# Rescheduling the YOCO trunk kernel: first-norm sums on the Vector engine, new PSUM bank maps for the V and K projections, earlier output-slab splits, reordered head epilogue

A Trainium2 kernel in raw Bass, reviewed for correctness before it was run.

## The reference

~~~python
import math
import jax, jax.numpy as jnp
from jax import lax
import numpy as np
D_MODEL = 1024
BATCH = 1
SEQ = 512
DEPTH = 2
N_A = DEPTH // 2
N_B = DEPTH - N_A
CONV_WIDTH = 3
N_HEADS = 8
HEAD_DIM = 64
V_DIM = 2 * HEAD_DIM
D_FF = 4 * D_MODEL
Q_BLOCK = 128
EPS = 1e-6
NEG_INF = -1e30
kernel_name = "yoco_shortconv_diffattn_trunk"
def rms_norm(x, g):
    xf = x.astype(jnp.float32)
    y = xf * lax.rsqrt(jnp.mean(xf * xf, axis=-1, keepdims=True) + EPS)
    return (y * g.astype(jnp.float32)).astype(x.dtype)
def lambda_init_fn(layer_idx):
    return 0.8 - 0.6 * math.exp(-0.3 * layer_idx)
def short_conv_mixer(h, w_in, conv_w, w_out):
    bcv = h @ w_in
    b_gate, c_gate, v = jnp.split(bcv, 3, axis=-1)
    u = c_gate * v
    u = lax.conv_general_dilated(
        u, conv_w[:, None, :].astype(u.dtype),
        window_strides=(1,), padding=[(CONV_WIDTH - 1, 0)],
        dimension_numbers=("NWC", "WIO", "NWC"),
        feature_group_count=D_MODEL)
    return (b_gate * u) @ w_out
def squared_relu_mlp(h, w_up, w_down):
    a = jax.nn.relu(h @ w_up)
    return (a * a) @ w_down
def shared_kv(x, kv_norm, w_kv, k_norm):
    b, s, _ = x.shape
    kv = rms_norm(x, kv_norm) @ w_kv
    k = kv[..., :N_HEADS * 2 * HEAD_DIM].reshape(b, s, N_HEADS, 2, HEAD_DIM)
    k = rms_norm(k, k_norm)
    v = kv[..., N_HEADS * 2 * HEAD_DIM:].reshape(b, s, N_HEADS, V_DIM)
    return k, v
def diff_attention(h, k, v, w_q, q_norm, lq1, lk1, lq2, lk2, sub_norm, w_o, lam_init):
    b, s, _ = h.shape
    q = (h @ w_q).reshape(b, s, N_HEADS, 2, HEAD_DIM)
    q = rms_norm(q, q_norm)
    lam = (jnp.exp(jnp.sum(lq1.astype(jnp.float32) * lk1.astype(jnp.float32)))
           - jnp.exp(jnp.sum(lq2.astype(jnp.float32) * lk2.astype(jnp.float32)))
           + lam_init)
    scale = HEAD_DIM ** -0.5
    outs = []
    for i in range(s // Q_BLOCK):
        q_end = (i + 1) * Q_BLOCK
        qb = q[:, i * Q_BLOCK:q_end]
        kb = k[:, :q_end]
        vb = v[:, :q_end]
        sc = jnp.einsum('bqhcd,bkhcd->bhcqk', qb, kb,
                        preferred_element_type=jnp.float32) * scale
        q_pos = i * Q_BLOCK + jnp.arange(Q_BLOCK)
        k_pos = jnp.arange(q_end)
        causal = k_pos[None, :] <= q_pos[:, None]
        p = jax.nn.softmax(jnp.where(causal, sc, NEG_INF), axis=-1)
        a = p[:, :, 0] - lam * p[:, :, 1]
        outs.append(jnp.einsum('bhqk,bkhe->bqhe', a.astype(vb.dtype), vb))
    o = jnp.concatenate(outs, axis=1)
    o = rms_norm(o, sub_norm) * (1.0 - lam_init)
    return o.reshape(b, s, N_HEADS * V_DIM) @ w_o
def setup_inputs(seed: int = 0) -> dict:
    key = jax.random.key(seed)
    ks = jax.random.split(key, 24)
    f32 = jnp.float32
    def nrm(k, shape, scale):
        return jax.random.normal(k, shape, f32) * scale
    def gain(k, shape):
        return 1.0 + 0.02 * jax.random.normal(k, shape, f32)
    D = D_MODEL
    return {
        "x": jax.random.normal(ks[0], (BATCH, SEQ, D), f32),
        "a_norm": gain(ks[1], (N_A, D)),
        "a_w_in": nrm(ks[2], (N_A, D, 3 * D), D ** -0.5),
        "a_conv": nrm(ks[3], (N_A, CONV_WIDTH, D), CONV_WIDTH ** -0.5),
        "a_w_out": nrm(ks[4], (N_A, D, D), D ** -0.5),
        "kv_norm": gain(ks[5], (D,)),
        "w_kv": nrm(ks[6], (D, N_HEADS * 2 * HEAD_DIM + N_HEADS * V_DIM), D ** -0.5),
        "k_norm": gain(ks[7], (HEAD_DIM,)),
        "b_norm": gain(ks[8], (N_B, D)),
        "w_q": nrm(ks[9], (N_B, D, N_HEADS * 2 * HEAD_DIM), D ** -0.5),
        "q_norm": gain(ks[10], (N_B, HEAD_DIM)),
        "lam_q1": nrm(ks[11], (N_B, HEAD_DIM), 0.1),
        "lam_k1": nrm(ks[12], (N_B, HEAD_DIM), 0.1),
        "lam_q2": nrm(ks[13], (N_B, HEAD_DIM), 0.1),
        "lam_k2": nrm(ks[14], (N_B, HEAD_DIM), 0.1),
        "sub_norm": gain(ks[15], (N_B, V_DIM)),
        "w_o": nrm(ks[16], (N_B, N_HEADS * V_DIM, D), (N_HEADS * V_DIM) ** -0.5),
        "mlp_norm": gain(ks[17], (DEPTH, D)),
        "w_up": nrm(ks[18], (DEPTH, D, D_FF), D ** -0.5),
        "w_down": nrm(ks[19], (DEPTH, D_FF, D), D_FF ** -0.5),
    }
def reference(x, a_norm, a_w_in, a_conv, a_w_out, kv_norm, w_kv, k_norm,
              b_norm, w_q, q_norm, lam_q1, lam_k1, lam_q2, lam_k2, sub_norm,
              w_o, mlp_norm, w_up, w_down):
    k_sh = None
    v_sh = None
    for l in range(DEPTH):
        if l < N_A:
            x = x + short_conv_mixer(rms_norm(x, a_norm[l]), a_w_in[l],
                                     a_conv[l], a_w_out[l])
        else:
            j = l - N_A
            x = x + diff_attention(rms_norm(x, b_norm[j]), k_sh, v_sh, w_q[j],
                                   q_norm[j], lam_q1[j], lam_k1[j], lam_q2[j],
                                   lam_k2[j], sub_norm[j], w_o[j],
                                   lambda_init_fn(l))
        x = x + squared_relu_mlp(rms_norm(x, mlp_norm[l]), w_up[l], w_down[l])
        if l == N_A - 1:
            k_sh, v_sh = shared_kv(x, kv_norm, w_kv, k_norm)
    return x
_drawn_inputs = setup_inputs
def setup_inputs(seed=0):
    import zlib
    import numpy as np
    out = dict(_drawn_inputs(seed))
    spreads = {}
    factors = {'kv_norm': 6.849,
     'k_norm': 8.0,
     'b_norm': 8.0,
     'q_norm': 8.0,
     'lam_k1': 3.357,
     'lam_q2': 3.85,
     'lam_k2': 5.641,
     'sub_norm': 8.0,
     'mlp_norm': 2.83}
    for name, (base, spread) in spreads.items():
        noise = np.random.default_rng([zlib.crc32(name.encode()), seed]).standard_normal(out[name].shape)
        drawn = base * np.exp(spread * noise) if base else spread * noise
        out[name] = __import__('jax').numpy.asarray(drawn.astype(out[name].dtype))
    for name, factor in factors.items():
        out[name] = (out[name] * factor).astype(out[name].dtype)
    return out
~~~

## The kernel before

This version passed the check below.

Parts that the change does not touch are left out, as marked.

~~~python
import math
from contextlib import ExitStack
import concourse.bass as bass
from concourse import mybir
F32 = mybir.dt.float32
F32R = mybir.dt.float32r
BF16 = mybir.dt.bfloat16
ALU = mybir.AluOpType
ACT = mybir.ActivationFunctionType
AX_X = mybir.AxisListType.X
P = 128
T = 512
TB = T // P
D = 1024
KC = D // P
F = 4 * D
NQ = 4
H = 8
HD = 64
EPS = 1e-6
NEG = -1e30
LAM_INIT = 0.8 - 0.6 * math.exp(-0.3 * 1)
SLAB = 1024
N_PAR = 12
RAW = 2
RING = 4
AHEAD = 2
ACC = 4
BC, STAT = 6, 7
B_Q, B_AT, B_O, B_BC = 4, 5, 6, 7
HEAD_AHEAD = 2
Q_BANK = (B_AT, B_Q)
WO_BANK = (B_Q, 1, 2, 3, 0, 1, 2, 3)
N_IN, N_OUT = 24, 8
S_IN = 0
S_OUT = S_IN + N_IN
S_MLP0 = S_OUT + N_OUT
S_V = S_MLP0 + NQ * 16
S_K = S_V + 8
S_Q = S_K + 8
S_WO = S_Q + H
S_MLP1 = S_WO + 8
S_END = S_MLP1 + NQ * 16
U_IN, U_OUT, U_MLP0, U_V, U_K, U_WO, U_MLP1 = 0, 24, 32, 96, 104, 112, 120
I_A, I_Z, I_M0, I_KV, I_Q, I_O, I_M1 = range(7)
# ... lines 46 to 64 left out
def build(nc, x, a_norm, a_w_in, a_conv, a_w_out, kv_norm, w_kv, k_norm, b_norm, w_q, q_norm,
          lam_q1, lam_k1, lam_q2, lam_k2, sub_norm, w_o, mlp_norm, w_up, w_down, out):
    with ExitStack() as ctx:
        def sb(name, shape, dt=F32):
            return ctx.enter_context(nc.sbuf_tensor(name, shape, dt))
        def sem(name):
            return ctx.enter_context(nc.semaphore(name))
# ... lines 72 to 107 left out
        ps = ctx.enter_context(nc.psum_tensor("ps", [P, 8, T], F32))
# ... lines 109 to 193 left out
        def _(sp):
            def load(n, src, off=0):
                if n >= RAW:
                    sp.wait_ge(s_wlo, off + n - RAW + 1)
                dst = w_raw[:, n % RAW, :].rearrange("p (k c) -> p k c", k=src.shape[1])
                sp.dma_start(dst, src).then_inc(s_raw[n % RAW], 16)
            def small(dst, src):
                sp.dma_start(dst, src).then_inc(s_par, 16)
            def cols(w, c):
                return w[:, :, c * P:(c + 1) * P]
            for t in range(TB):
                sp.dma_start(x_tok[:, t, :], x_d[:, t, :]).then_inc(s_x[t], 16)
            for j in range(KC):
                for i, part in enumerate((1, 2, 0)):
                    load(S_IN + 3 * j + i, cols(win_d, part * KC + j))
                if j == 2:
                    with nc.allow_non_contiguous_dma(reason="gains: one float a feature"):
                        small(gains[:, g_m0:g_m1 + 1, :], mlp_norm.rearrange("l (k p) -> p l k", p=P))
                        small(gains[:, g_kv, :], kv_norm.rearrange("(k p) -> p k", p=P))
                        small(gains[:, g_b, :], b_norm.rearrange("l (k p) -> p (l k)", p=P))
                if j == 4:
                    with nc.allow_non_contiguous_dma(reason="gains: one float a feature"):
                        for c in range(2):
                            small(hg[c * HD:(c + 1) * HD, 0:1], q_norm.rearrange("l d -> d l"))
                            small(hg[c * HD:(c + 1) * HD, 1:2], k_norm.rearrange("(d o) -> d o", o=1))
                        small(hg[:, 2:3], sub_norm.rearrange("l d -> d l"))
                if j == 6:
                    for i, v in enumerate((lam_q1, lam_k1, lam_q2, lam_k2)):
# ... lines 222 to 241 left out
            for m in range(KC):
                sp.wait_ge(s_fc, m + 1)
                sp.dma_start(out_d[:, :, m * P:(m + 1) * P],
                             kv[:, m, :].rearrange("p (t c) -> p t c", t=TB)).then_inc(s_out, 16)
            sp.wait_ge(s_out, 16 * KC)
        @block.gpsimd
        def _(pool):
            nc.gpsimd.memset(ident[:], 0.0).then_inc(s_zero, 1)
            nc.gpsimd.memset(maskb[:], 0.0).then_inc(s_zero, 1)
            pool.wait_ge(s_zero, 2)
            nc.gpsimd.affine_select(out=ident[:], in_=ident[:], compare_op=ALU.not_equal, fill=1.0, base=0,
                                    pattern=[[-1, P]], channel_multiplier=1).then_inc(s_zero, 1)
            nc.gpsimd.affine_select(out=maskb[:], in_=maskb[:], compare_op=ALU.is_ge, fill=NEG, base=0,
                                    pattern=[[-1, P]], channel_multiplier=1).then_inc(s_zero, 1)
            nc.gpsimd.memset(mhalf[:], -0.5).then_inc(s_zero, 1)
            zero = [(t, b, j) for t in (at_hi, at_lo) for b, j in ((0, 1), (1, 3))]
            def norm(i):
                if i > 0:
                    pool.wait_ge(s_nst, i)
                nc.gpsimd.memset(sqsum, 0.0).then_inc(s_zero, 1)
                pool.wait_ge(s_zero, 6 + i + (4 if i == NORM_M1 else 0))
                for m in range(KC):
                    pool.wait_ge(s_sq, 8 * i + m + 1)
                    nc.gpsimd.tensor_tensor(sqsum, sqsum, sqb[m % 2], ALU.add).then_inc(s_add, 1)
                    pool.wait_ge(s_add, 8 * i + m + 1)
                pool.wait_ge(s_nms, i + 1)
                nc.gpsimd.tensor_tensor(rcol[:, i, :], nms[:, i, :], mhalf[:, 0:TB], ALU.pow).then_inc(s_nrc, 1)
            norm(NORM_A)
            norm(NORM_M0)
            norm(NORM_B)
            def inverse_rms(i, b):
                pool.wait_ge(s_qms, i * 2 + 2)
                nc.gpsimd.tensor_tensor(qpw[:], qms[:, b, :], mhalf[:], ALU.pow).then_inc(s_qrs, 1)
                pool.wait_ge(s_qrs, i * 2 + 1)
            def k_scale(i, b, sq):
                inverse_rms(i, b)
                nc.gpsimd.tensor_tensor(sq.rearrange("p (t c d) -> p t c d", t=TB, c=2),
# ... lines 279 to 281 left out
            def make_q_scale(h, b):
                inverse_rms(h + H, b)
                nc.gpsimd.tensor_tensor(q_scale[:, b, :].rearrange("p (t c) -> p t c", c=2), qpw[:].rearrange("p (t c) -> p t c", c=2),
                                        rcol[:, NORM_B, :].unsqueeze(2).to_broadcast([P, TB, 2]), ALU.mult).then_inc(s_qrs, 1)
            def out_scale(h):
                pool.wait_ge(s_oms, h + 1)
                nc.gpsimd.tensor_tensor(ors[:], oms[:], mhalf[:], ALU.pow).then_inc(s_ors, 1)
            pool.wait_ge(s_alo, 32)
            pool.wait_ge(s_used, S_V)
            for t, b, j in zero:
                nc.gpsimd.memset(t[b][:, j, 0:P].bitcast(F32), 0.0).then_inc(s_zero, 1)
            def k_lo_part(h, b):
                pool.wait_ge(s_khi, h + 1)
                nc.gpsimd.tensor_tensor(k_lo[b], kv[:, bass.ds(h, 1), :].rearrange("p a b -> p (a b)"), k_hi[b].bitcast(F32),
                                        ALU.subtract).then_inc(s_klo, 1)
# ... lines 297 to 302 left out
            def v_split(h):
                pool.wait_ge(s_vhi, h + 1)
                nc.gpsimd.tensor_tensor(v_lo, v_all[:, :, bass.ds(h * P, P)], v_hi.bitcast(F32), ALU.subtract).then_inc(s_vlo, 1)
            def out_lo(h):
                pool.wait_ge(s_hi, h + (8 * I_O + 1))
                nc.gpsimd.tensor_tensor(h2[:, 1, bass.ds(h, 1), :].rearrange("p a b -> p (a b)"), o_sb,
                                        h2[:, 0, bass.ds(h, 1), :].rearrange("p a b -> p (a b)").bitcast(F32),
# ... lines 310 to 323 left out
        def _(pe):
            def wait_slab(n, off=0):
                pe.wait_ge(s_wlo, off + n + 1)
            def wait_acc(u, off=0):
                if u >= ACC:
                    pe.wait_ge(s_acc, off + u - ACC + 1)
            def product(bank, n, src, ks, wait_chunk=None, ks0=0, total=KC):
                s = slot(n)
                for k in ks:
                    if wait_chunk is not None:
                        wait_chunk(k)
                    for i, (w, half) in enumerate(((w_hi, 0), (w_hi, 1), (w_lo, 0))):
                        last = nc.tensor.matmul(ps[:, bank, :], w[:, s, k * P:(k + 1) * P], src(half, k),
                                                start=(k == 0 and i == 0), stop=(k == total - 1 and i == 2))
                return last
            def operand(i):
                return lambda half, k: h_of[i][:, half, k, :]
            def chunks_of(i):
                return lambda k: pe.wait_ge(s_lo, 8 * i + k + 1)
            def dense(n, u, i, first=False):
                wait_acc(u)
                wait_slab(n)
                product(u % ACC, n, operand(i), range(KC), chunks_of(i) if first else None).then_inc(s_used, 1)
            def norm_sums(i):
                pe.wait_ge(s_add, 8 * (i + 1))
                for t in range(TB):
                    last = nc.tensor.matmul(ps[:, STAT, 2 * t:2 * t + 2], sqsum[:, t * P:(t + 1) * P], ones2[:],
                                            start=True, stop=True)
                last.then_inc(s_nst, 1)
            def spread(bank, col, done, times=P):
                for t in range(TB):
                    last = nc.tensor.matmul(ps[:, bank, t * P:(t + 1) * P], col(t), ident[:], start=True, stop=True)
                last.then_inc(done, 1)
            def norm_spread(i):
                pe.wait_ge(s_nrc, i + 1)
                spread(BC, lambda t: rcol[:, i, t:t + 1].to_broadcast([P, P]), s_nbc)
            pe.wait_ge(s_zero, 5)
            pe.wait_ge(s_cst, 5)
            for t in range(TB):
# ... lines 363 to 378 left out
            def mlp(layer, base, ubase, inp, norm):
                def quarter(q, first=False, last=False):
                    for j in range(8):
                        wait_acc(ubase + j, q * 16)
                        wait_slab(base + j, q * 16)
                        product((ubase + j) % ACC, base + j, operand(inp), range(KC),
                                chunks_of(inp) if first and j == 0 else None).then_inc(s_used, 1)
                        if first and j == 0:
                            norm_sums(norm)
                        if first and j == 1:
                            norm_spread(norm)
                    for m in range(8):
# ... lines 391 to 394 left out
                        product((ubase + m) % ACC, base + 8 + m, lambda half, k: ah[:, 8 * half + k, :],
                                range(KC), act_chunk if m == 0 else None).then_inc(s_used, 1)
                        if last and layer == 1 and m >= 1:
                            final(m - 1)
# ... lines 399 to 404 left out
            def final(m):
                pe.wait_ge(s_acc, U_MLP1 + 16 * (NQ - 1) + 8 + m + 1)
                if m >= 2:
                    pe.wait_ge(s_fc, m - 1)
                for t in range(TB):
                    last = nc.tensor.transpose(ps[:, BC + m % 2, t * P:(t + 1) * P], xT[:, m, t * P:(t + 1) * P], ident[:])
                last.then_inc(s_fT, 1)
            mlp(0, S_MLP0, U_MLP0, I_M0, NORM_M0)
            for g in range(2):
                for kk in range(4):
                    n = S_V + 4 * g + kk
                    wait_slab(n)
                    s = slot(n)
                    for t in range(TB):
                        if kk == 0:
                            wait_acc(U_V + 4 * g + t)
                        for k2 in range(2):
                            k = 2 * kk + k2
                            if g == 0 and t == 0:
                                pe.wait_ge(s_lo, 8 * I_KV + k + 1)
                            for i, (half, w) in enumerate(((0, w_hi), (0, w_lo), (1, w_hi))):
                                last = nc.tensor.matmul(ps[:, (U_V + t) % ACC, :], h2[:, half, k, t * P:(t + 1) * P],
                                                        w[:, s, k2 * T:(k2 + 1) * T],
                                                        start=(k == 0 and i == 0), stop=(k == KC - 1 and i == 2))
                    last.then_inc(s_used, 1)
                    if g == 0 and kk == 0:
                        norm_sums(NORM_B)
            def head_sums(i, sq, bank, at):
                pe.wait_ge(s_qsq, i + 1)
                if not at_start(i):
                    pe.wait_ge(s_qms, i * 2)
                for t in range(TB):
                    last = nc.tensor.matmul(ps[:, bank, at + 2 * t:at + 2 * t + 2], sq[:, t * P:(t + 1) * P], comp2[:],
                                            start=True, stop=True)
                last.then_inc(s_qst, 1)
            def k_spread(i):
                pe.wait_ge(s_qrs, i * 2 + 2)
                if i > 0:
                    pe.wait_ge(s_qn, i)
                spread(BC, lambda t: sq_qk[i % 2][:, t * P:(t + 1) * P], s_qbc)
            for i in range(H + 2):
                if i < H:
                    wait_acc(U_K + i)
                bank = (U_K + i) % ACC if i < H else Q_BANK[i - H]
                if i == H:
                    pe.wait_ge(s_acc, U_K)
                wait_slab(S_K + i)
                inp = I_KV if i < H else I_Q
                product(bank, S_K + i, operand(inp), range(0, 3), chunks_of(I_Q) if i == H else None)
                if i >= 1:
                    head_sums(i - 1, sq_qk[(i - 1) % 2], STAT, 0)
                product(bank, S_K + i, operand(inp), range(3, KC), chunks_of(I_Q) if i == H else None).then_inc(s_used, 1)
                if 1 <= i <= H:
                    k_spread(i - 1)
            pe.wait_ge(s_acc, U_WO)
            def scores(h, i, b):
                if i == 0:
# ... lines 462 to 504 left out
            def project(h, b, ks):
# ... lines 506 to 509 left out
                return product(B_Q, S_Q + b, operand(I_Q), ks)
            def project_out(m, bank, ks):
                if 0 in ks:
                    wait_slab(S_WO + m)
                return product(bank, S_WO + m, operand(I_O), ks, chunks_of(I_O))
            def head(h, b, prev, nxt, far):
# ... lines 516 to 548 left out
                if far is not None:
                    project(far, b, range(6, KC)).then_inc(s_used, 1)
                elif nxt is not None:
                    project_out(0, B_Q, range(3, 4))
# ... lines 553 to 567 left out
            project_out(1, 1, range(6, 7))
            project_out(0, B_Q, range(6, 7))
            pe.wait_ge(s_on, H - 1)
            out_sums(H - 1)
            for m in range(2, ACC):
                wait_acc(U_WO + m)
                project_out(m, m, range(0, 7))
                if m == 2:
                    out_spread(H - 1)
            for m in range(ACC):
                project_out(m, WO_BANK[m], range(7, 8)).then_inc(s_used, 1)
            for m in range(ACC, KC):
                dense(S_WO + m, U_WO + m, I_O)
            mlp(1, S_MLP1, U_MLP1, I_M1, NORM_M1)
        @block.scalar
        def _(act):
            with nc.allow_non_contiguous_dma(reason="gains: one float a feature"):
                act.dma_start(gains[:, g_a, :], a_norm.rearrange("l (k p) -> p (l k)", p=P)).then_inc(s_gain_a, 16)
                act.dma_start(conv[:, :, :], a_conv.rearrange("l w (k p) -> p (l w) k", p=P)).then_inc(s_conv, 16)
            def split(n, off=0):
                act.wait_ge(s_raw[n % RAW], off * (16 // RAW) + 16 * (n // RAW + 1))
                if freed(n):
                    act.wait_ge(s_used, off + freed(n))
                nc.scalar.activation(w_hi[:, slot(n), :], w_raw[:, n % RAW, :], ACT.Copy).then_inc(s_whi, 1)
            def chunk_hi(i, m, g):
                nc.scalar.activation(h_of[i][:, 0, m, :], xT[:, m, :], ACT.Copy, scale=gains[:, g, m:m + 1]).then_inc(s_hi, 1)
            def square(i, m):
                if 8 * i + m >= 2:
                    act.wait_ge(s_add, 8 * i + m - 1)
                nc.scalar.activation(sqb[m % 2], xT[:, m, :], ACT.Square).then_inc(s_sq, 1)
            def row_scales(count):
                act.wait_ge(s_nbc, count)
                nc.scalar.activation(rB[:], ps[:, BC, :], ACT.Copy).then_inc(s_rB, 1)
            for t in range(TB):
                act.wait_ge(s_xt, 2 * t + 2)
                nc.scalar.activation(xT[:, 4:8, t * P:(t + 1) * P],
                                     ps[:, 2 * t + 1, :].rearrange("p (k q) -> p k q", k=4), ACT.Copy).then_inc(s_xa, 1)
            act.wait_ge(s_gain_a, 16)
            act.wait_ge(s_xd, TB)
            act.wait_ge(s_xa, TB)
            chunk_hi(I_A, 0, g_a)
            split(0)
            for m in range(1, KC):
                chunk_hi(I_A, m, g_a)
                if m == 5:
                    split(1)
            for m in range(KC):
                square(NORM_A, m)
            for n in range(N_IN):
                split(n + AHEAD)
                if n == 1:
                    row_scales(1)
                if n % 3 == 2:
                    j = n // 3
                    act.wait_ge(s_mix, 9 * (j + 1))
                    nc.scalar.activation(h2[:, 0, j, :], mix[5 + j % 2], ACT.Copy).then_inc(s_hi, 1)
            for m in range(KC):
                split(S_OUT + m + AHEAD)
                act.wait_ge(s_acc, U_OUT + m + 1)
                if m == 0:
                    act.wait_ge(s_par, 16 * N_PAR)
# ... lines 629 to 649 left out
            def after0(m):
                act.wait_ge(s_acc, U_MLP0 + 56 + m + 1)
                chunk_hi(I_KV, m, g_kv)
                square(NORM_B, m)
# ... lines 654 to 660 left out
            def k_hi_part(h, b):
                nc.scalar.activation(k_hi[b], kv[:, bass.ds(h, 1), :].rearrange("p a b -> p (a b)"), ACT.Copy).then_inc(s_khi, 1)
            def take_q(h, b, bank, sq):
                nc.scalar.activation(q_hi[b], ps[:, bank, :], ACT.Copy, scale=hgs[:, 0:1]).then_inc(s_qhi, 1)
                nc.scalar.activation(sq, ps[:, bank, :], ACT.Square).then_inc(s_qsq, 1)
            for i in range(H):
                split(S_K + i + AHEAD)
                act.wait_ge(s_acc, U_K + i + 1)
                if i >= 2:
                    act.wait_ge(s_qbc, i - 1)
                nc.scalar.activation(sq_qk[i % 2], raw_qk[i % 2], ACT.Square).then_inc(s_qsq, 1)
            for h in range(2):
                k_hi_part(h, h)
            for h in range(2):
                act.wait_ge(s_used, S_Q + h + 1)
                act.wait_ge(s_cst, 12)
                act.wait_ge(s_qbc, H + h - 1)
# ... lines 678 to 694 left out
            def v_split(h):
                if not at_start(h):
                    act.wait_ge(s_pv, h * 2)
                nc.scalar.activation(v_hi, v_all[:, :, bass.ds(h * P, P)], ACT.Copy).then_inc(s_vhi, 1)
            def copy_o(h):
                act.wait_ge(s_pv, h * 2 + 2)
# ... lines 701 to 703 left out
                else:
                    act.wait_ge(s_hi, h + 8 * I_O)
                    act.wait_ge(s_lo, h + 8 * I_O)
                    act.wait_ge(s_ost, h)
                nc.scalar.activation(o_sb, ps[:, B_O, :], ACT.Copy).then_inc(s_oc, 1)
                nc.scalar.activation(o_sq, ps[:, B_O, :], ACT.Square).then_inc(s_oc, 1)
            def out_hi(h):
                act.wait_ge(s_on, h + 1)
                nc.scalar.activation(h2[:, 0, bass.ds(h, 1), :].rearrange("p a b -> p (a b)"), o_sb, ACT.Copy).then_inc(s_hi, 1)
            def next_slab(h, b):
                n = S_Q + HEAD_AHEAD + 1 + b
                off = h - b
                act.wait_ge(s_raw[n % RAW], off * 8 + 16 * (n // RAW + 1))
                act.wait_ge(s_used, off + n - 1)
                nc.scalar.activation(w_hi[:, n % 2, :], w_raw[:, n % RAW, :], ACT.Copy).then_inc(s_whi, 1)
            def head(h, b, prev, nxt, far):
# ... lines 720 to 738 left out
                if far is not None:
                    act.wait_ge(s_used, far + (S_Q + 1))
                    act.wait_ge(s_qst, far + H)
                    take_q(far, b, B_Q, sq_qk[0])
                weights_hi(h, 3)
                if prev is not None:
                    out_hi(prev)
            exps(0, 0, 0)
            heads(act, head)
            copy_o(H - 1)
            out_hi(H - 1)
            for m in range(KC):
                if m < 2 or m >= ACC:
                    split(S_WO + m + (ACC if m < 2 else AHEAD))
                act.wait_ge(s_acc, U_WO + m + 1)
                chunk_hi(I_M1, m, g_m1)
                square(NORM_M1, m)
            def after1(m):
                if m >= 1:
                    copy_out(m - 1)
            def copy_out(m):
                act.wait_ge(s_fT, m + 1)
                nc.scalar.activation(kv[:, m, :], ps[:, BC + m % 2, :], ACT.Copy).then_inc(s_fc, 1)
            mlp(1, S_MLP1, U_MLP1, 3, after1)
            copy_out(KC - 1)
        @block.vector
        def _(dve):
            V = nc.vector
            mixed = [0]
            def mix_step(ins, wait=True):
                mixed[0] += 1
                ins.then_inc(s_mix, 1)
                dve.wait_ge(s_mix, mixed[0])
            def split(n, off=0):
                dve.wait_ge(s_whi, off + n + 1)
                V.tensor_tensor(w_lo[:, slot(n), :], w_raw[:, n % RAW, :], w_hi[:, slot(n), :].bitcast(F32),
                                ALU.subtract).then_inc(s_wlo, 1)
            def chunk_lo(i, m, g):
                dve.wait_ge(s_hi, 8 * i + m + 1)
                V.scalar_tensor_tensor(h_of[i][:, 1, m, :], xT[:, m, :], gains[:, g, m:m + 1],
                                       h_of[i][:, 0, m, :].bitcast(F32), ALU.mult, ALU.subtract).then_inc(s_lo, 1)
            def residual(n, bank, m, off=0):
                dve.wait_ge(s_used, off + n + 1)
                V.tensor_tensor(xT[:, m, :], ps[:, bank, :], xT[:, m, :], ALU.add).then_inc(s_acc, 1)
            def mean_squares(i):
                dve.wait_ge(s_nst, i + 1)
                V.tensor_scalar(nms[:, i, :], ps[:, STAT, 0:2 * TB].rearrange("p (t c) -> p t c", c=2)[:, :, 0], 1.0 / D, EPS,
                                ALU.mult, ALU.add).then_inc(s_nms, 1)
            V.memset(ones2[:], 1.0).then_inc(s_cst, 1)
            V.memset(comp2[:], 0.0).then_inc(s_cst, 1)
            dve.wait_ge(s_cst, 2)
            V.memset(comp2[0:HD, 0:1], 1.0).then_inc(s_cst, 1)
            V.memset(comp2[HD:P, 1:2], 1.0).then_inc(s_cst, 1)
            V.memset(mix[2][:, 0:2], 0.0).then_inc(s_mix, 1)
            mixed[0] += 1
            dve.wait_ge(s_zero, 3)
            V.tensor_copy(identb[:], ident[:]).then_inc(s_cst, 1)
            for t in range(TB):
                dve.wait_ge(s_xt, 2 * t + 1)
                V.tensor_copy(xT[:, 0:4, t * P:(t + 1) * P],
                              ps[:, 2 * t, :].rearrange("p (k q) -> p k q", k=4)).then_inc(s_xd, 1)
            dve.wait_ge(s_gain_a, 16)
            dve.wait_ge(s_xd, TB)
            dve.wait_ge(s_xa, TB)
            chunk_lo(I_A, 0, g_a)
            split(0)
            for m in range(1, KC):
                chunk_lo(I_A, m, g_a)
                if m == 5:
                    split(1)
            cr, u, t0, br = mix[0], work[:, U0:U0 + T + 2], mix[1], mix[4]
            for n in range(N_IN):
                if n == 0:
                    split(AHEAD)
                    mean_squares(NORM_A)
                    split(1 + AHEAD)
                    dve.wait_ge(s_rB, 1)
                    dve.wait_ge(s_conv, 16)
                elif n > 1:
                    split(n + AHEAD)
                j = n // 3
                acc = ps[:, (U_IN + n) % ACC, :]
                dve.wait_ge(s_used, n + 1)
                if n % 3 == 0:
                    V.tensor_tensor(cr, acc, rB[:], ALU.mult).then_inc(s_acc, 1)
                    dve.wait_ge(s_acc, n + 1)
                    mix_step(V.tensor_tensor(cr, cr, rB[:], ALU.mult))
                elif n % 3 == 1:
                    V.tensor_tensor(u[:, 2:T + 2], acc, cr, ALU.mult).then_inc(s_acc, 1)
                    dve.wait_ge(s_acc, n + 1)
                    mix_step(V.tensor_scalar(t0, u[:, 0:T], conv[:, 0, j:j + 1], None, ALU.mult))
                    mix_step(V.scalar_tensor_tensor(t0, u[:, 1:T + 1], conv[:, 1, j:j + 1], t0, ALU.mult, ALU.add))
                    mix_step(V.scalar_tensor_tensor(t0, u[:, 2:T + 2], conv[:, 2, j:j + 1], t0, ALU.mult, ALU.add))
                else:
                    V.tensor_tensor(br, acc, rB[:], ALU.mult).then_inc(s_acc, 1)
                    dve.wait_ge(s_acc, n + 1)
                    if j >= 2:
                        dve.wait_ge(s_hi, 8 * I_Z + j - 1)
# ... lines 837 to 840 left out
                    dve.wait_ge(s_hi, 8 * I_Z + j + 1)
                    V.tensor_tensor(h2[:, 1, j, :], z, h2[:, 0, j, :].bitcast(F32), ALU.subtract).then_inc(s_lo, 1)
            for m in range(KC):
                split(S_OUT + m + AHEAD)
                residual(S_OUT + m, (U_OUT + m) % ACC, m)
                dve.wait_ge(s_acc, U_OUT + m + 1)
                if m == 0:
                    dve.wait_ge(s_par, 16 * N_PAR)
                chunk_lo(I_M0, m, g_m0)
            def mlp(layer, base, ubase, norm, scales, after):
                def unit(j, q):
                    c = 32 * layer + j + 1
                    dve.wait_ge(s_used, q * 16 + base + j + 1)
                    if not (at_start(q) and layer == 0 and j < 2):
                        dve.wait_ge(s_ahi, q * 8 + c - 2)
                    V.scalar_tensor_tensor(mix[j % 2], ps[:, (ubase + j) % ACC, :], 0.0, rB[:], ALU.max, ALU.mult).then_inc(s_r, 1)
                    dve.wait_ge(s_r, q * 8 + c)
                    V.tensor_tensor(mix[2], mix[j % 2], mix[j % 2], ALU.mult).then_inc(s_acc, 1)
                    dve.wait_ge(s_acc, q * 16 + ubase + j + 1)
                    dve.wait_ge(s_ahi, q * 8 + c)
                    V.tensor_tensor(ah[:, 8 + j, :], mix[2], ah[:, j, :].bitcast(F32), ALU.subtract).then_inc(s_alo, 1)
# ... lines 862 to 881 left out
            def after0(m):
                dve.wait_ge(s_acc, U_MLP0 + 56 + m + 1)
                chunk_lo(I_KV, m, g_kv)
            mlp(0, S_MLP0, U_MLP0, NORM_M0, 2, after0)
            def lambda_and_gains():
                for i in range(2):
                    V.tensor_tensor_reduce(out=lamp[:], in0=lamv[:, 2 * i, :], in1=lamv[:, 2 * i + 1, :], scale=1.0, scalar=0.0,
                                           op0=ALU.mult, op1=ALU.add, accum_out=lams[:, i:i + 1]).then_inc(s_cst, 1)
                    dve.wait_ge(s_cst, 6 + i)
                for i, c in enumerate((HD ** -0.5, 1.0, 1.0 - LAM_INIT)):
# ... lines 892 to 894 left out
                dve.wait_ge(s_cst, 11)
                V.tensor_scalar(lams[:, 5:6], lams[:, 4:5], -LAM_INIT, None, ALU.add).then_inc(s_cst, 1)
            for n in range(8):
                split(S_V + n + AHEAD)
                if n == 0:
                    mean_squares(NORM_B)
                chunk_lo(I_Q, n, g_b)
                if n == 1:
                    lambda_and_gains()
                if n % 4 == 3:
                    g = n // 4
                    dve.wait_ge(s_nrc, NORM_B + 1)
                    dve.wait_ge(s_used, S_V + n + 1)
                    for t in range(TB):
                        V.tensor_scalar(v_all[:, t, g * T:(g + 1) * T], ps[:, (U_V + t) % ACC, :], rcol[:, NORM_B, t:t + 1], None,
                                        ALU.mult).then_inc(s_acc, 1)
            V.scalar_tensor_tensor(r2[:], rcol[:, NORM_B, :], 1.0 / HD, rcol[:, NORM_B, :], ALU.mult, ALU.mult).then_inc(s_cst, 1)
            dve.wait_ge(s_cst, 13)
            def head_ms(i, b, bank, at):
                dve.wait_ge(s_qst, i + 1)
                if not (isinstance(i, int) and i < 2):
                    dve.wait_ge(s_qrs, i * 2 - 3)
                V.tensor_tensor(qms[:, b, :].rearrange("p (t c) -> p t c", c=2),
                                ps[:, bank, at:at + 8].rearrange("p (t c) -> p t c", c=2),
                                r2[:].unsqueeze(2).to_broadcast([P, TB, 2]), ALU.mult).then_inc(s_qms, 1)
                dve.wait_ge(s_qms, i * 2 + 1)
                V.tensor_scalar(qms[:, b, :], qms[:, b, :], EPS, None, ALU.add).then_inc(s_qms, 1)
            def k_norm_step(i):
                dve.wait_ge(s_qbc, i + 1)
                V.scalar_tensor_tensor(kv[:, i, :], raw_qk[i % 2], hgs[:, 1:2], ps[:, BC, :], ALU.mult, ALU.mult).then_inc(s_qn, 1)
            def q_lo_part(h, b, bank):
                dve.wait_ge(s_qhi, h + 1)
                dve.wait_ge(s_qsq, h + (H + 1))
                V.scalar_tensor_tensor(q_lo[b], ps[:, bank, :], hgs[:, 0:1], q_hi[b].bitcast(F32),
                                       ALU.mult, ALU.subtract).then_inc(s_qlo, 1)
            for i in range(H):
                split(S_K + i + AHEAD)
                if i >= 1:
                    head_ms(i - 1, (i - 1) % 2, STAT, 0)
                dve.wait_ge(s_used, S_K + i + 1)
                if i >= 2:
                    dve.wait_ge(s_qn, i - 1)
                V.tensor_copy(raw_qk[i % 2], ps[:, (U_K + i) % ACC, :]).then_inc(s_acc, 1)
                if i >= 1:
                    k_norm_step(i - 1)
            head_ms(H - 1, 1, STAT, 0)
            q_lo_part(0, 0, Q_BANK[0])
            k_norm_step(H - 1)
            split(S_Q + 2)
            head_ms(H, 0, STAT, 0)
            q_lo_part(1, 1, Q_BANK[1])
            def row_max(h, i, hb):
                b = i % 2
                kw = (i + 1) * P
                if i == 0:
# ... lines 950 to 955 left out
                V.tensor_tensor(bias[:, b, :], nmax[:, b, :], q_scale[:, hb, 2 * i:2 * i + 2], ALU.mult).then_inc(s_mx, 1)
            def weights(h, i):
                b = i % 2
                kw = (i + 1) * P
# ... lines 960 to 964 left out
                dve.wait_ge(s_sc, h * 8 + 2 * i + 2)
                V.scalar_tensor_tensor(p1, p1, rinv[:, b, 0:1], p2, ALU.mult, ALU.add).then_inc(s_at, 1)
            def weights_lo(h, i):
                dve.wait_ge(s_Thi, h * 4 + i + 1)
# ... lines 969 to 971 left out
            def out_ms(h):
                dve.wait_ge(s_ost, h + 1)
                if not at_start(h):
                    dve.wait_ge(s_ors, h)
                V.tensor_scalar(oms[:], ps[:, B_BC, 0:8], 1.0 / P, EPS, ALU.mult, ALU.add).then_inc(s_oms, 1)
            def out_norm(h):
                dve.wait_ge(s_obc, h + 1)
# ... lines 979 to 984 left out
            def head(h, b, prev, nxt, far):
# ... lines 986 to 993 left out
                weights_lo(h, 0)
                row_max(h, 3, b)
                weights(h, 2)
                weights_lo(h, 1)
                if prev is not None:
                    out_ms(prev)
                if nxt is not None:
                    row_max(nxt, 0, 1 - b)
                weights(h, 3)
                weights_lo(h, 2)
                if nxt is not None:
                    row_max(nxt, 1, 1 - b)
                    weights(nxt, 0)
                if prev is not None:
                    out_norm(prev)
                if far is not None:
                    q_lo_part(far, b, B_Q)
                if nxt is None:
                    split(S_WO + 3)
                weights_lo(h, 3)
            row_max(0, 0, 0)
            row_max(0, 1, 0)
            head_ms(H + 1, 1, STAT, 0)
            weights(0, 0)
            heads(dve, head)
            out_ms(H - 1)
            out_norm(H - 1)
            for m in range(KC):
                if m < 2 or m >= ACC:
                    split(S_WO + m + (ACC if m < 2 else AHEAD))
                residual(S_WO + m, WO_BANK[m], m)
                dve.wait_ge(s_acc, U_WO + m + 1)
                chunk_lo(I_M1, m, g_m1)
            mlp(1, S_MLP1, U_MLP1, NORM_M1, 3, lambda m: None)
_INS = ["x", "a_norm", "a_w_in", "a_conv", "a_w_out", "kv_norm", "w_kv", "k_norm", "b_norm", "w_q", "q_norm",
        "lam_q1", "lam_k1", "lam_q2", "lam_k2", "sub_norm", "w_o", "mlp_norm", "w_up", "w_down"]
def kernel(**inputs):
    import numpy as np
    import concourse.bacc as bacc
    from concourse.bass_utils import run_bass_kernel_spmd
    nc = bacc.Bacc("TRN2", target_bir_lowering=False, num_devices=1)
    arrays, args = {}, []
    for name in _INS:
        a = np.ascontiguousarray(inputs[name])
        arrays[f"in_{name}"] = a
        args.append(nc.dram_tensor(f"in_{name}", a.shape, mybir.dt.from_np(a.dtype), kind="ExternalInput").ap())
    out = nc.dram_tensor("out_x", (1, T, D), F32, kind="ExternalOutput").ap()
# ... lines 1041 to 1044 left out
~~~

## The change

The change shortens stalls between phases. The first RMS norm's sum of squares moves from GpSimd to the Vector engine, and the conv taps load from the sync queue. The second half of V goes into the idle banks 4 and 5, so the tensor engine can start it, and then K, before the earlier results are evacuated. The output projection splits its slabs sooner and drops a wait made needless by `WO_BANK[0] = B_Q`, and each head finishes `out_norm` and `q_lo_part` before the next head's `weights(nxt, 0)`.

~~~diff
--- before.py
+++ after.py
@@ -29,8 +29,11 @@
 BC, STAT = 6, 7
 B_Q, B_AT, B_O, B_BC = 4, 5, 6, 7
 HEAD_AHEAD = 2
 Q_BANK = (B_AT, B_Q)
+WO_SPLITS = ((4, 5), (6,), (7,), (), (), (), (8,), (9,))
+V_BANK = (0, 1, 2, 3, 4, 5, 0, 1)
+K_BANK = (2, 3, 0, 1, 2, 3, 0, 1)
 WO_BANK = (B_Q, 1, 2, 3, 0, 1, 2, 3)
 N_IN, N_OUT = 24, 8
 S_IN = 0
 S_OUT = S_IN + N_IN
@@ -205,8 +208,11 @@
                 sp.dma_start(x_tok[:, t, :], x_d[:, t, :]).then_inc(s_x[t], 16)
             for j in range(KC):
                 for i, part in enumerate((1, 2, 0)):
                     load(S_IN + 3 * j + i, cols(win_d, part * KC + j))
+                    if j == 0 and i == 1:
+                        with nc.allow_non_contiguous_dma(reason="conv taps: one float a feature"):
+                            sp.dma_start(conv[:, :, :], a_conv.rearrange("l w (k p) -> p (l w) k", p=P)).then_inc(s_conv, 16)
                 if j == 2:
                     with nc.allow_non_contiguous_dma(reason="gains: one float a feature"):
                         small(gains[:, g_m0:g_m1 + 1, :], mlp_norm.rearrange("l (k p) -> p l k", p=P))
                         small(gains[:, g_kv, :], kv_norm.rearrange("(k p) -> p k", p=P))
@@ -255,16 +261,16 @@
                                     pattern=[[-1, P]], channel_multiplier=1).then_inc(s_zero, 1)
             nc.gpsimd.memset(mhalf[:], -0.5).then_inc(s_zero, 1)
             zero = [(t, b, j) for t in (at_hi, at_lo) for b, j in ((0, 1), (1, 3))]
             def norm(i):
-                if i > 0:
+                if i > NORM_A:
                     pool.wait_ge(s_nst, i)
-                nc.gpsimd.memset(sqsum, 0.0).then_inc(s_zero, 1)
-                pool.wait_ge(s_zero, 6 + i + (4 if i == NORM_M1 else 0))
-                for m in range(KC):
-                    pool.wait_ge(s_sq, 8 * i + m + 1)
-                    nc.gpsimd.tensor_tensor(sqsum, sqsum, sqb[m % 2], ALU.add).then_inc(s_add, 1)
-                    pool.wait_ge(s_add, 8 * i + m + 1)
+                    nc.gpsimd.memset(sqsum, 0.0).then_inc(s_zero, 1)
+                    pool.wait_ge(s_zero, 5 + i + (4 if i == NORM_M1 else 0))
+                    for m in range(KC):
+                        pool.wait_ge(s_sq, 8 * i + m + 1)
+                        nc.gpsimd.tensor_tensor(sqsum, sqsum, sqb[m % 2], ALU.add).then_inc(s_add, 1)
+                        pool.wait_ge(s_add, 8 * i + m + 1)
                 pool.wait_ge(s_nms, i + 1)
                 nc.gpsimd.tensor_tensor(rcol[:, i, :], nms[:, i, :], mhalf[:, 0:TB], ALU.pow).then_inc(s_nrc, 1)
             norm(NORM_A)
             norm(NORM_M0)
@@ -416,15 +422,18 @@
                     wait_slab(n)
                     s = slot(n)
                     for t in range(TB):
                         if kk == 0:
-                            wait_acc(U_V + 4 * g + t)
+                            if g == 0:
+                                wait_acc(U_V + t)
+                            elif V_BANK[4 + t] < B_Q:
+                                pe.wait_ge(s_acc, U_V + V_BANK[4 + t] + 1)
                         for k2 in range(2):
                             k = 2 * kk + k2
                             if g == 0 and t == 0:
                                 pe.wait_ge(s_lo, 8 * I_KV + k + 1)
                             for i, (half, w) in enumerate(((0, w_hi), (0, w_lo), (1, w_hi))):
-                                last = nc.tensor.matmul(ps[:, (U_V + t) % ACC, :], h2[:, half, k, t * P:(t + 1) * P],
+                                last = nc.tensor.matmul(ps[:, V_BANK[4 * g + t], :], h2[:, half, k, t * P:(t + 1) * P],
                                                         w[:, s, k2 * T:(k2 + 1) * T],
                                                         start=(k == 0 and i == 0), stop=(k == KC - 1 and i == 2))
                     last.then_inc(s_used, 1)
                     if g == 0 and kk == 0:
@@ -442,12 +451,14 @@
                 if i > 0:
                     pe.wait_ge(s_qn, i)
                 spread(BC, lambda t: sq_qk[i % 2][:, t * P:(t + 1) * P], s_qbc)
             for i in range(H + 2):
-                if i < H:
+                bank = K_BANK[i] if i < H else Q_BANK[i - H]
+                if i < 2:
+                    pe.wait_ge(s_acc, U_V + K_BANK[i] + 1)
+                elif i < H:
                     wait_acc(U_K + i)
-                bank = (U_K + i) % ACC if i < H else Q_BANK[i - H]
-                if i == H:
+                else:
                     pe.wait_ge(s_acc, U_K)
                 wait_slab(S_K + i)
                 inp = I_KV if i < H else I_Q
                 product(bank, S_K + i, operand(inp), range(0, 3), chunks_of(I_Q) if i == H else None)
@@ -576,15 +587,17 @@
                     out_spread(H - 1)
             for m in range(ACC):
                 project_out(m, WO_BANK[m], range(7, 8)).then_inc(s_used, 1)
             for m in range(ACC, KC):
-                dense(S_WO + m, U_WO + m, I_O)
+                if m > ACC:
+                    wait_acc(U_WO + m)
+                wait_slab(S_WO + m)
+                product(WO_BANK[m], S_WO + m, operand(I_O), range(KC)).then_inc(s_used, 1)
             mlp(1, S_MLP1, U_MLP1, I_M1, NORM_M1)
         @block.scalar
         def _(act):
             with nc.allow_non_contiguous_dma(reason="gains: one float a feature"):
                 act.dma_start(gains[:, g_a, :], a_norm.rearrange("l (k p) -> p (l k)", p=P)).then_inc(s_gain_a, 16)
-                act.dma_start(conv[:, :, :], a_conv.rearrange("l w (k p) -> p (l w) k", p=P)).then_inc(s_conv, 16)
             def split(n, off=0):
                 act.wait_ge(s_raw[n % RAW], off * (16 // RAW) + 16 * (n // RAW + 1))
                 if freed(n):
                     act.wait_ge(s_used, off + freed(n))
@@ -604,11 +617,10 @@
                                      ps[:, 2 * t + 1, :].rearrange("p (k q) -> p k q", k=4), ACT.Copy).then_inc(s_xa, 1)
             act.wait_ge(s_gain_a, 16)
             act.wait_ge(s_xd, TB)
             act.wait_ge(s_xa, TB)
-            chunk_hi(I_A, 0, g_a)
             split(0)
-            for m in range(1, KC):
+            for m in range(KC):
                 chunk_hi(I_A, m, g_a)
                 if m == 5:
                     split(1)
             for m in range(KC):
@@ -747,10 +759,10 @@
             heads(act, head)
             copy_o(H - 1)
             out_hi(H - 1)
             for m in range(KC):
-                if m < 2 or m >= ACC:
-                    split(S_WO + m + (ACC if m < 2 else AHEAD))
+                for n in WO_SPLITS[m]:
+                    split(S_WO + n)
                 act.wait_ge(s_acc, U_WO + m + 1)
                 chunk_hi(I_M1, m, g_m1)
                 square(NORM_M1, m)
             def after1(m):
@@ -799,14 +811,20 @@
                               ps[:, 2 * t, :].rearrange("p (k q) -> p k q", k=4)).then_inc(s_xd, 1)
             dve.wait_ge(s_gain_a, 16)
             dve.wait_ge(s_xd, TB)
             dve.wait_ge(s_xa, TB)
-            chunk_lo(I_A, 0, g_a)
             split(0)
-            for m in range(1, KC):
+            for m in range(KC):
                 chunk_lo(I_A, m, g_a)
                 if m == 5:
                     split(1)
+            for m in range(KC):
+                dve.wait_ge(s_sq, m + 1)
+                if m == 0:
+                    V.tensor_copy(sqsum, sqb[0]).then_inc(s_add, 1)
+                else:
+                    V.tensor_tensor(sqsum, sqsum, sqb[m % 2], ALU.add).then_inc(s_add, 1)
+                dve.wait_ge(s_add, m + 1)
             cr, u, t0, br = mix[0], work[:, U0:U0 + T + 2], mix[1], mix[4]
             for n in range(N_IN):
                 if n == 0:
                     split(AHEAD)
@@ -905,9 +923,9 @@
                     g = n // 4
                     dve.wait_ge(s_nrc, NORM_B + 1)
                     dve.wait_ge(s_used, S_V + n + 1)
                     for t in range(TB):
-                        V.tensor_scalar(v_all[:, t, g * T:(g + 1) * T], ps[:, (U_V + t) % ACC, :], rcol[:, NORM_B, t:t + 1], None,
+                        V.tensor_scalar(v_all[:, t, g * T:(g + 1) * T], ps[:, V_BANK[n - 3 + t], :], rcol[:, NORM_B, t:t + 1], None,
                                         ALU.mult).then_inc(s_acc, 1)
             V.scalar_tensor_tensor(r2[:], rcol[:, NORM_B, :], 1.0 / HD, rcol[:, NORM_B, :], ALU.mult, ALU.mult).then_inc(s_cst, 1)
             dve.wait_ge(s_cst, 13)
             def head_ms(i, b, bank, at):
@@ -933,9 +951,9 @@
                     head_ms(i - 1, (i - 1) % 2, STAT, 0)
                 dve.wait_ge(s_used, S_K + i + 1)
                 if i >= 2:
                     dve.wait_ge(s_qn, i - 1)
-                V.tensor_copy(raw_qk[i % 2], ps[:, (U_K + i) % ACC, :]).then_inc(s_acc, 1)
+                V.tensor_copy(raw_qk[i % 2], ps[:, K_BANK[i], :]).then_inc(s_acc, 1)
                 if i >= 1:
                     k_norm_step(i - 1)
             head_ms(H - 1, 1, STAT, 0)
             q_lo_part(0, 0, Q_BANK[0])
@@ -1002,14 +1020,15 @@
                 weights(h, 3)
                 weights_lo(h, 2)
                 if nxt is not None:
                     row_max(nxt, 1, 1 - b)
-                    weights(nxt, 0)
                 if prev is not None:
                     out_norm(prev)
                 if far is not None:
                     q_lo_part(far, b, B_Q)
-                if nxt is None:
+                if nxt is not None:
+                    weights(nxt, 0)
+                else:
                     split(S_WO + 3)
                 weights_lo(h, 3)
             row_max(0, 0, 0)
             row_max(0, 1, 0)
@@ -1018,10 +1037,10 @@
             heads(dve, head)
             out_ms(H - 1)
             out_norm(H - 1)
             for m in range(KC):
-                if m < 2 or m >= ACC:
-                    split(S_WO + m + (ACC if m < 2 else AHEAD))
+                for n in WO_SPLITS[m]:
+                    split(S_WO + n)
                 residual(S_WO + m, WO_BANK[m], m)
                 dve.wait_ge(s_acc, U_WO + m + 1)
                 chunk_lo(I_M1, m, g_m1)
             mlp(1, S_MLP1, U_MLP1, NORM_M1, 3, lambda m: None)
~~~

## The check

The check is the build for the chip, then a run in the instruction-level simulator with its race detector on. The run must end, and the outputs must be finite and agree with the reference within bounds. The ways it can end:

A. it passes
B. a data race: two accesses to the same memory (SBUF, PSUM or DRAM) that nothing orders, a PSUM bank conflict among them
C. a semaphore race: a wait that different increments can meet, or an increment or clear that is not ordered with a wait and can change what the wait sees
D. deadlock or hang: instructions wait on each other for ever, whether the build finds the cycle, the simulator stops, or the run times out
E. NaN or inf turns up in an output or on the way
F. wrong values: finite, but they differ from the reference by more than the check allows
G. a read of memory that was never written or still holds another tile's data, or an access out of bounds
H. the build refuses the kernel: no space, an operand or instruction that the hardware rules do not allow, or a check of the builder such as low-precision accumulation
I. the chip stops the program with an error

## The review, before the run

**First norm.** ACT writes `sqb[m % 2]` and DVE reads it after `dve.wait_ge(s_sq, m + 1)`. ACT overwrites a buffer only after `s_add >= m - 1`, which is the add that read it. DVE waits for each add before the next, so the `sqsum` read-after-write is closed. PE reads at `s_add >= 8`. Pool's first `sqsum` memset waits `s_nst >= 1`, so the increments 1..8 (DVE) and 9.. (Pool) on `s_add` cannot mix. There is no cycle: all of DVE's `chunk_lo` and `split(1)` need only ACT work that ACT issues before its squares.

**`mhalf`.** Pool no longer waits on `s_zero` before the NORM_A `pow`. The order survives indirectly. PE passes `pe.wait_ge(s_zero, 5)`, then signals `s_nst`. DVE signals `s_nms`, and Pool waits on that.

**`s_zero` counts.** There are 5 setup increments, so M0 waits 6 and B waits 7. The four zero blocks bring the count to 11, and M1 waits 5+3+4 = 12. All agree. The count after the zero blocks has dropped from 12 to 11. An unshown consumer still waiting for 12 would hang in the heads, because the 12th increment now belongs to `norm(NORM_M1)`. No visible wait does this, and the author renumbered the formula. This place deserves the least trust.

**Conv.** One DMA, one semaphore and `s_conv >= 16`. It sits before load 2, the first load that waits. Safe.

**V banks.** Group 0 is unchanged. Group 1 uses 4, 5, 0, 1. Banks 4 and 5 last held the opening transposes, whose reads PE follows through `s_xd`/`s_xa` and `s_lo`. Bank 0 waits `s_acc >= 97` and bank 1 waits 98, the evacuations of units 0 and 1. DVE reads `V_BANK[n - 3 + t]`: indices 0..3 at n=3 and 4..7 at n=7. They match.

**K banks.**
- i=0, bank 2, waits 99; i=1, bank 3, waits 100 (V units 2 and 3).
- i=2, bank 0, waits 103; i=3, bank 1, waits 104 (V units 6 and 7).
- i=4..7 wait 105..108, the K units four earlier, each in the same bank.
- Both Q products wait 104, so V's banks 4 and 5 are drained.

DVE reads `K_BANK[i]`. The Trainium skill's PSUM page makes any two engines in one bank and quadrant a collision; none is left here.

**Output projection.** Bank 0 for m=4 has no explicit wait. Residual 0 reads bank 4, so nothing from this phase occupies bank 0. Its last readers belong to the final head's scores. Their results feed `s_on`, `s_hi` and `s_lo`, and PE has already waited for chunk 7 of `I_O`. m=5..7 wait 114..116, the residuals of banks 1..3. MLP1's first unit waits 117, residual 4 in bank 0.

**Slab splits.** Both engines run 4,5 | 6 | 7 | – | – | – | 8 | 9, the same sequence as before. With the four-slot ring, slabs 4..7 need slabs 0..3 consumed. PE finishes those without waiting for any residual. Load 6 needs split 4, already done at m=0. Slabs 8 and 9 need slabs 4 and 5, which PE can finish by then. No cycle.

**Head order.** `out_norm(prev)` and `q_lo_part(far)` already preceded `weights_lo(h, 3)`. PE's use of `weights(nxt, 0)` is the next transpose into `B_AT`. That bank is full with block 3 until `weights_lo(h, 3)`, so neither moved step can depend on it. The `s_sc` counts are private to `weights`, so its order there holds. The last head keeps `split(S_WO + 3)` in place.

**Numerics, shapes and initialisation.** Seeding by copy replaces 0 + x, which is equivalent here. `sqsum` is written before it is read, and operand shapes are unchanged.

Chances: A 0.80, B 0.05, C 0.02, D 0.08, E 0.01, F 0.02, G 0.01, H 0.01, I 0.00.

Forecast: A

## The result

The version passed the check.

## Which parts matter

Each of these was run through the same check:

- the change without its part at lines 259 to 426 (from `if i > 0:`) of the kernel before: failed with a data race ("RaceCondition: Single-core race (core 0) / WRITE(work) without proper synchronization with prior op WRITE(work) which is Pool instruction #11, but this WRITE is only synchronized with Pool instructions through #10. / Prior Instruction I-506 :  PL Memset out=[dt.float32@work_set+3584:[[4096, 128], [1, 512]]] mode=Const constant=0  update:S[s_zero]++1")
- the change without its part at lines 446 to 586 (from `if i < H:`) of the kernel before: failed with a data race ("RaceCondition: Single-core race (core 0) / WRITE(conv) without proper synchronization with prior op WRITE(conv) that updates s_conv to 16, but this WRITE only waited on s_conv >= 0. Both are SDMA packets (numbered per (queue, engine) ring, over the whole run, in the order their producers registered them): prior is packets on HWDGE queue of Activation (qActDynamicHW) engines 0,1,2,3,4,5,6,7,8,9,10,11,12,13,14,15 (#1 on engine 0); current is packets on HWDGE queue of SP (qSPDynamicHW) engines 0,1,2,3,4,5,6,7,8,9,10,11,12,13,14,15 (#6 on engine 0): differen")
- the change without its part at lines 809 to 937 (from `cr, u, t0, br = mix[0], work[:, U0:U0 + T + 2], mix[1], mix[4]`) of the kernel before: deadlocked ("DeadlockException: Deadlock detected! / simulate(): machine quiescent with 54 timeline(s) still parked — deadlock: /   core 0 I-507: parked on SemWait { wait: SyncWait { sync_type: semaphore, id: 123, ant_name: Some("s_nms"), wait_mode: sem_ge_imm, wait_value: Some(1), wait_reg: None }, receive_overhead_ns: 35 }")

## Why

**First-norm sums.** Two runs with a part left out show that this change has two halves that must come together.

DVE now writes `sqsum`, with `V.tensor_copy(sqsum, sqb[0]).then_inc(s_add, 1)` and seven adds. Pool's memset and adds moved under `if i > NORM_A:`. Pool next writes `sqsum` only after `pool.wait_ge(s_nst, i)`, which PE raises after reading it.

With the part at lines 259 to 426 left out, Pool's first memset came back. The check reported a race on `work` against "PL Memset out=[dt.float32@work_set+3584:...". The message does not print the second writer. DVE's new copy is the fitting one, since no line orders it after that memset.

With the part at lines 809 to 937 left out, nobody did the first sums and the run deadlocked. In code order:
- ACT's `square(NORM_A, 2)` waits for `s_add >= 1`, ahead of its `split(n + AHEAD)` loop.
- DVE's `split(AHEAD)` waits for `s_whi >= 3`, ahead of `mean_squares(NORM_A)`, which would raise `s_nms`.
- Pool's `pool.wait_ge(s_nms, i + 1)` is the parked wait that was printed.

ACT waits for an add that no engine issues, DVE waits for ACT's third split, and Pool waits for DVE. The printed wait is the end of the chain.

**Conv taps.** One DMA now writes `conv`, from SP, and `s_conv` reaches 16 once. With the part at lines 446 to 586 left out, ACT's `conv` DMA came back beside SP's. The check then found two writes of `conv` on two queues: "this WRITE only waited on s_conv >= 0".

**`s_zero`.** The first memset's increment is gone, so the waits became `5 + i + (4 if i == NORM_M1 else 0)`: 6, 7 and 12. The increments are 5 at setup, one each for M0 and B, four for the zero blocks, then one for M1. Had the formula kept 6, M0 would have waited for 7 with only 6 raised and hung (not run). `mhalf` stays ordered through `pe.wait_ge(s_zero, 5)`, then `s_nst`, `s_nms` and Pool.

**V and K banks.** V group 1 waits 97 and 98 for banks 0 and 1. No printed line between the opening transposes and V uses banks 4 and 5. K waits 99 and 100 for banks 2 and 3, then 103 and 104 for banks 0 and 1, then 105 to 108. `wait_acc` still serves K from i=2 because `V_BANK[6]` and `V_BANK[7]` are 0 and 1, the banks of `K_BANK[2]` and `K_BANK[3]`. PE and DVE read the same tables. A table used on one side only would make DVE read another bank than PE wrote (the omitted-part runs contained such a mismatch, but each reported another failure first).

**Output projection.** Residual 0 reads bank 4, so m=4 in bank 0 need not wait for it. m=5 to 7 wait 114 to 116. `WO_SPLITS` gives both engines the old order 4 to 9, with 5, 6 and 7 earlier and 4, 8 and 9 where they were.

**Not settled.** Each omitted part spans several edits, and only its first failure is reported. The bank tables, `WO_SPLITS`, the dropped wait on bank 0 and the move of `weights(nxt, 0)` were never isolated. The last two lean on lines left out, so for them only the pass of the whole change speaks.

## On a chip

No chip run is shown. The Trainium skill's PSUM page says that two engines in one bank and quadrant at once raise an error or corrupt data, so on a chip the bank maps rest on the counted `s_acc` waits, and on left-out lines for bank 0 of the output projection and for V's banks 4 and 5. Whether the reordering saves time is also not shown.

## The review in hindsight

The forecast was right. The steps that decided it were the increment counts: 1 to 8 on `s_add` from DVE before Pool's 9 onwards, `s_zero` at 6, 7 and 12, and each V and K unit's `s_acc` value matched to its bank. The review also found the indirect order that replaced the lost wait in front of the `mhalf` read.

Its main doubt, an unseen wait for 12 on `s_zero`, was a fair one. The pass shows that no such wait stops the run.

One flaw is real but small. The clearing of bank 0 ("Its last readers belong to the final head's scores") and of the head order ("The `s_sc` counts are private to `weights`") is stated as closed, though the deciding lines are left out. Those were inferences and should have been marked so. The review also did not note that the Q products' wait for 104 adds nothing, because the K product at i=4 has already waited for 105.

## What to carry to other kernels

When work moves from one engine or queue to another, check that the old issuer is gone and the new one present. Here a leftover Pool memset and a leftover `conv` DMA each raced, and missing DVE sums deadlocked.
When an increment disappears, recount every later wait on that semaphore, and find what else orders the data the removed wait protected.
In a deadlock report, walk back from the printed wait: here it was on `s_nms`, while the missing increments were on `s_add`.
